# A change to a kernel

A Trainium2 kernel in Tile. Each change is traced through the code before it is run; then its result is given, and at the end why.

## The inputs

From the reference program:

~~~python
D_MODEL = 2048
BATCH = 1
SEQ = 256
DEPTH = 1
MEM_LEN = 256
RMS_EPS = 1e-6
MLSTM_HEADS = 4
MLSTM_WIDTH = D_MODEL // 2
MLSTM_V_DIM = MLSTM_WIDTH // MLSTM_HEADS
MLSTM_QK_DIM = MLSTM_V_DIM // 2
MLSTM_QK_WIDTH = MLSTM_HEADS * MLSTM_QK_DIM
MLSTM_CHUNK = 64
GATE_SOFTCAP = 15.0
RWKV_WIDTH = D_MODEL // 2
RWKV_HEAD = 64
RWKV_HEADS = RWKV_WIDTH // RWKV_HEAD
RWKV_DECAY_RANK = 64
RWKV_A_RANK = 64
RWKV_GATE_RANK = 160
RWKV_GN_EPS = 64e-5
MLSTM_COLS = (MLSTM_QK_WIDTH, MLSTM_QK_WIDTH, MLSTM_WIDTH, MLSTM_WIDTH, MLSTM_HEADS, MLSTM_HEADS)
RWKV_COLS = (RWKV_WIDTH, RWKV_WIDTH, RWKV_WIDTH, RWKV_DECAY_RANK, RWKV_A_RANK, RWKV_GATE_RANK)
MLSTM_TOTAL = sum(MLSTM_COLS)
RWKV_TOTAL = sum(RWKV_COLS)
GATE_TOTAL = 2 * D_MODEL
IN_COLS = MLSTM_TOTAL + RWKV_TOTAL + GATE_TOTAL
XATTN_HEADS = 4
XATTN_HEAD_DIM = 128
XATTN_WIDTH = XATTN_HEADS * XATTN_HEAD_DIM
D_FF = 4 * D_MODEL
CONV_WIDTH = 3
kernel_name = "hybrid_mlstm_rwkv7_gated_xattn_convffn"
~~~

The reference program's inputs, by name, type and shape:

~~~text
x: float32 [1, 256, 2048]
mem: float32 [1, 256, 2048]
mix_pre_norm: float32 [1, 2048]
w_in: float32 [1, 2048, 10536]
mlstm_b_i: float32 [1, 4]
mlstm_b_f: float32 [1, 4]
mlstm_head_norm: float32 [1, 1024]
rwkv_mu: float32 [1, 3360]
rwkv_w0: float32 [1, 1024]
rwkv_w_up: float32 [1, 64, 1024]
rwkv_a0: float32 [1, 1024]
rwkv_a_up: float32 [1, 64, 1024]
rwkv_g_up: float32 [1, 160, 1024]
rwkv_k_k: float32 [1, 1024]
rwkv_k_a: float32 [1, 1024]
rwkv_r_k: float32 [1, 16, 64]
rwkv_ln_g: float32 [1, 1024]
rwkv_ln_b: float32 [1, 1024]
w_branch_a: float32 [1, 1024, 2048]
w_branch_b: float32 [1, 1024, 2048]
w_mix_out: float32 [1, 2048, 2048]
mix_post_norm: float32 [1, 2048]
xattn_pre_norm: float32 [1, 2048]
mem_norm: float32 [1, 2048]
xattn_wq: float32 [1, 2048, 512]
xattn_wkv: float32 [1, 2048, 1024]
xattn_wo: float32 [1, 512, 2048]
xattn_post_norm: float32 [1, 2048]
ffn_pre_norm: float32 [1, 2048]
ffn_w_up: float32 [1, 2048, 16384]
ffn_conv_w: float32 [1, 3, 16384]
ffn_conv_b: float32 [1, 16384]
ffn_w_down: float32 [1, 8192, 2048]
ffn_post_norm: float32 [1, 2048]
~~~

## The kernel

This version passes the check below. Parts that the changes do not touch are left out, as marked.

~~~python
import math
from contextlib import ExitStack
import numpy as np
import concourse.bass as bass
import concourse.tile as tile
from concourse import mybir
F32 = mybir.dt.float32
F32R = mybir.dt.float32r
AF = mybir.ActivationFunctionType
ALU = mybir.AluOpType
AX = mybir.AxisListType
P = 128
D = 2048
S = 256
# ... lines 15 to 20 left out
_COLS = [
    ("mixg", 16), ("xg", 16), ("mg", 16), ("fg", 16), ("hn", 8), ("mu", 27),
    ("a0", 8), ("w0", 8), ("kk", 8), ("ka", 8), ("rk", 8), ("lng", 8), ("lnb", 8),
# ... lines 24 to 52 left out
class Spread:
# ... lines 54 to 71 left out
    def add(self, gen, chain=0, phase=0, back=False, ahead_of=None, free=False):
        s = {"gen": gen, "done": False, "gap": chain, "next": self.tick + phase, "free": free}
        if ahead_of in self.back:
            self.back.insert(self.back.index(ahead_of), s)
        else:
            (self.chains if chain else self.back if back else self.bulk).append(s)
        return s
# ... lines 79 to 95 left out
    def patience(self, s, n):
        for _ in range(n):
# ... lines 98 to 113 left out
def _layer(ctx, tc, nc, d, dbg):
    act, dve = Meter(nc.scalar, 200.0, 0.83), Meter(nc.vector, 70.0, 1.04)
    pool, pe, sp = nc.gpsimd, nc.tensor, nc.sync
    side = Spread(act, dve)
    cp = ctx.enter_context(tc.tile_pool(name="cp", bufs=1))
    wp = ctx.enter_context(tc.tile_pool(name="wp", bufs=4))
    mp = ctx.enter_context(tc.tile_pool(name="mp", bufs=1))
    pp = ctx.enter_context(tc.tile_pool(name="pp", bufs=4, space=bass.MemoryType.PSUM))
# ... lines 122 to 129 left out
    def C(name, tag, shape=None, dt=F32):
        return mp.tile(shape or [P, S], dt, tag=tag, bufs=1, name=name)
    def small(name, shape, bufs=2):
        return mp.tile(shape, F32, tag="sm_" + name, bufs=bufs, name=name)
    def acc(name, shape=None):
        return pp.tile(shape or [P, 512], F32, tag="acc", bufs=4, name=name)
    def aux(name, shape=None):
        return pp.tile(shape or [P, 512], F32, tag="aux", bufs=4, name=name)
    def mm(out, lhsT, rhs, start=True, stop=True):
        pe.matmul(out, lhsT, rhs, start=start, stop=stop, skip_group_check=True)
    def keep_warm(n):
        q = aux("warm", [P, P])
        for _ in range(n):
# ... lines 143 to 148 left out
    up = C("up", "bg0", [P, 1024])
    def pcol(n, i=0, w=1):
        return par[:, PC[n] + i:PC[n] + i + w]
    def ccol(n, w, o=0):
        return con[:, CC[n] + o:CC[n] + o + w]
    ident = ccol("id", 128)
    E2 = [slice(0, 64), slice(64, 128)]
# ... lines 156 to 162 left out
    bf = C("bf", "ysb0", [P, P])
    pool.memset(bf, 0.0)
    for e in range(2):
        pool.memset(bf[E2[e], e * 64:e * 64 + 64], 1.0)
    pool.tensor_copy(bones, bf)
    seg = C("seg", "m1")
# ... lines 169 to 172 left out
    def rstd_of(out, ss, n, eps=EPS):
        v = small("var", [P, 8])[:, 0:out.shape[1]]
        dve.tensor_scalar(v, ss, 1.0 / n, eps, op0=ALU.mult, op1=ALU.add)
# ... lines 176 to 179 left out
    def split(hi, lo, src):
        act.copy(hi, src)
        dve.tensor_sub(lo, src, hi)
    def split_gain(hi, lo, src, g):
        act.activation(hi, src, AF.Identity, scale=g)
        dve.scalar_tensor_tensor(lo, src, g, hi, op0=ALU.mult, op1=ALU.subtract)
    def bc(ap, n):
        return ap.unsqueeze(1).broadcast_to((ap.shape[0], n, ap.shape[1]))
    class Stat:
# ... lines 189 to 193 left out
        def start(self):
            self.acc = C(self.name, self.tag, [P, 2, S])
        def square(self):
            return C("sq", f"{self.sq}{self.n % 2}", [P, 2, S])
        def add(self, src):
            if self.n == 0:
                self.start()
                act.activation(self.acc, src, AF.Square)
            else:
                q = self.square()
                act.activation(q, src, AF.Square)
                dve.tensor_add(self.acc, self.acc, q)
            self.n += 1
        def fold(self):
            dve.tensor_add(self.acc[:, 0], self.acc[:, 0], self.acc[:, 1])
        def ones_of(self, vs, start=False, stop=False):
            if start:
                self.q = aux("stb", [P, S])
            for i, v in enumerate(vs):
                mm(self.q, ones.broadcast_to((P, P)), v, start=start and i == 0, stop=stop and i + 1 == len(vs))
        def last(self):
            self.rb = cp.tile([P, S], F32, tag="strb", bufs=1, name=self.name + "_b")
            act.activation(self.rb, self.q, AF.Ln, scale=1.0 / D, bias=epsc)
            act.activation(self.rb, self.rb, AF.Exp, scale=-0.5)
            self.done = True
        def column(self):
            q = aux("st", [P, 2])
# ... lines 221 to 224 left out
        def row(self):
            q = aux("stb", [P, S])
            for t in range(2):
                mm(q[:, t * P:(t + 1) * P], self.rc[:, t:t + 1].broadcast_to((P, P)), ident)
            return q
        def column_of_sums(self, n=1):
            self.fold()
            for _ in range(n):
# ... lines 233 to 235 left out
            for _ in range(n):
                yield
            self.done = True
        def early_column(self):
            self.fold()
            for _ in range(5):
# ... lines 242 to 249 left out
    def block(kind, srcs, xs, evac, before=None, cols=512, pool_=None, pre=None, bankwise=False, tail=0):
# ... lines 251 to 255 left out
    class Feed:
# ... lines 257 to 275 left out
                    r = wp.tile(list(s.shape), F32, tag="raw", bufs=4, name="raw")
# ... lines 277 to 288 left out
        def hi(self, upto):
            while self.ns <= min(upto, len(self.src) - 1):
                self.dma(self.ns)
                r = self.raw[self.ns]
                wh = self.staged("wh", r, self.ns)
                nc.scalar.copy(wh, r)
                self.st[self.ns] = [wh, None]
                self.ns += 1
        def first(self):
            r, wh, wl = self.raw.pop(0), self.staged("wh", self.src[0], 0), self.staged("wl", self.src[0], 0)
            nc.vector.tensor_copy(wh[:, 0], r[:, 0])
            for kj in range(2):
                x_split(0, kj)
                if kj:
                    nc.scalar.copy(wh[:, 1], r[:, 1])
                nc.vector.tensor_sub(wl[:, kj], r[:, kj], wh[:, kj])
            self.st[0] = [wh, wl]
            self.ns = self.nl = 1
        def lo(self, upto):
            self.hi(upto)
            while self.nl <= min(upto, len(self.src) - 1):
                r = self.raw.pop(self.nl)
                wl = self.staged("wl", r, self.nl)
                nc.vector.tensor_sub(wl, r, self.st[self.nl][0])
                self.st[self.nl][1] = wl
                self.nl += 1
    def halves(banks, wx, first, last, g):
        wh, wl, xh, xl = wx
        c = slice(g * S, (g + 1) * S)
        for t in range(2):
            o, r = banks[g][:, t], slice(t * P, t * P + P)
            mm(o, xh[:, r], wh[:, c], start=(first and t == 0), stop=False)
            mm(o, xl[:, r], wh[:, c], start=False, stop=False)
            mm(o, xh[:, r], wl[:, c], start=False, stop=last)
    def tm_products(o, t, c, wx, first, last):
        wh, wl, xh, xl = wx
        t = slice(t // P * P, t // P * P + P)
        c = slice(c, c + o.shape[1])
        mm(o, xh[:, t], wh[:, c], start=first, stop=False)
        mm(o, xl[:, t], wh[:, c], start=False, stop=False)
        mm(o, xh[:, t], wl[:, c], start=False, stop=last)
# ... lines 330 to 342 left out
    def run():
        order = visits()
        feed = Feed([("xv" if b is xv else b["kind"], s) for b, c0, c1 in order for s in b["srcs"][c0:c1]])
# ... lines 346 to 351 left out
        for b, c0, c1 in order:
            if c0 == 0:
# ... lines 354 to 359 left out
                for _ in range(n):
# ... lines 361 to 366 left out
                if b["bankwise"]:
                    b["apart"] = aux("fm", [P, S])
            banks, nm, k = b["banks"], b["cols"] // P, b["k"]
            nk = sum(s.shape[1] for s in b["srcs"])
            srcs, tail = b["srcs"][c0:c1], []
# ... lines 372 to 375 left out
            for ci, s in enumerate(srcs):
                if b["pre"]:
                    b["pre"](ci, feed)
# ... lines 379 to 384 left out
                wh, wl = feed.st.pop(i)
                for kj in range(s.shape[1]):
                    xh, xl = b["xs"](k) if kj else ahead
                    first, last = k == 0, k == nk - 1
                    if b["kind"] == "fm":
                        steps = []
                        for m in range(nm):
                            o = banks[m // 2][:, m % 2]
                            a, c = wh[:, kj, m * P:(m + 1) * P], wl[:, kj, m * P:(m + 1) * P]
# ... lines 394 to 404 left out
                    elif b is xv:
                        for g in range(2):
                            halves(banks, (wh[:, kj], wl[:, kj], xh, xl), first, last, g)
                    else:
                        for g, o in enumerate(banks):
                            n = o.shape[1]
                            tm_products(o, g * P * n // b["cols"], g * n % b["cols"], (wh[:, kj], wl[:, kj], xh, xl),
# ... lines 412 to 419 left out
            if nt:
# ... lines 421 to 430 left out
                for g, o in enumerate(banks):
                    if b["kind"] == "tm":
                        for si, (wh, wl, xh, xl) in enumerate(steps):
                            if b is xv:
                                halves(banks, (wh, wl, xh, xl), False, si == n - 1, g)
                            else:
                                tm_products(o, g * P * 512 // b["cols"], g * 512 % b["cols"], (wh, wl, xh, xl), False,
# ... lines 438 to 440 left out
                    else:
# ... lines 442 to 444 left out
                        for ti, (si, m) in enumerate(turns):
                            if g and ti == 2 * n - 2:
                                b["mid"](banks)
                            wh, wl, xh, xl = steps[si]
                            c = slice((g * 2 + m) * P, (g * 2 + m + 1) * P)
                            q = b["apart"] if g and m else o[:, m]
                            mm(q, wh[:, c], xh, start=ti == 0 or (bool(g and m) and si == 0), stop=False)
                            mm(q, wh[:, c], xl, start=False, stop=False)
                            mm(q, wl[:, c], xh, start=False, stop=si == n - 1)
# ... lines 454 to 472 left out
    def x_split(c, j):
        split_gain(hh[:, c * 2 + j], hl[:, c * 2 + j], xq[c][:, j], pcol("mixg", c * 2 + j))
# ... lines 475 to 479 left out
    def pre_r0(ci, feed):
        if ci == 0:
# ... lines 482 to 486 left out
        if ci + 3 < 8:
            x_piece(ci + 3)
        else:
            for c in range((ci - 5) * 2, (ci - 5) * 2 + 2):
                st0.add(xq[c])
        if ci == 4:
            sp.dma_start(con, d["con"])
    def pre_sm(ci, feed):
        if ci == 0:
            sp.dma_start(up[0:64], d["w_up"])
        if ci == 1:
            sp.dma_start(up[64:128], d["a_up"])
    M, tasks = {}, {}
    flip = [0]
    def PR():
        flip[0] += 1
        if flip[0] % 2:
            M["pr"] = C("pr", "bg1", [P, 2, 2, S])
        return M["pr"][:, 1 - flip[0] % 2]
    def shiftmix(out, pr, mi, rows=slice(0, P)):
        act.activation(out[rows], pr[rows], AF.Copy, scale=om[rows, mi:mi + 1])
        dve.scalar_tensor_tensor(out[rows, 1:S], pr[rows, 0:S - 1], pcol("mu", mi)[rows], out[rows, 1:S],
                                 op0=ALU.mult, op1=ALU.add)
    def statistic():
        dve.tensor_scalar(om, pcol("mu", 0, 27), -1.0, 1.0, op0=ALU.mult, op1=ALU.add)
        dve.tensor_scalar(oka, pcol("ka", 0, 8), -1.0, 1.0, op0=ALU.mult, op1=ALU.add)
# ... lines 513 to 516 left out
    def sm_evac(ps):
        s1, s2 = T2("smw"), C("smr", "mt1", [P, 2, 96])
        pool.memset(s2, 0.0)
        for t in range(2):
            r = st0.rc[:, t:t + 1]
            act.activation(s1[:, t], ps[t][:, 0:256], AF.Copy, scale=r)
            act.activation(s2[:, t, 0:36], ps[t][:, 256:292], AF.Copy, scale=r)
            act.activation(s2[:, t, 64:68], ps[t][:, 292:296], AF.Copy, scale=r)
        for _ in range(3):
            yield
        pr, p2 = aux("smT", [P, 2, S]), aux("smT", [P, S])
        for j in range(2):
            for t in range(2):
                pe.transpose(pr[:, j, t * P:(t + 1) * P], s1[:, t, j * P:(j + 1) * P], ident)
        for t in range(2):
            pe.transpose(p2[0:96, t * P:(t + 1) * P], s2[:, t], ident)
        wa, gl = C("wa", "m0"), T2("gl")
        gl0, gl1 = gl[:, 0], gl[:, 1]
        shiftmix(wa, pr[:, 0], 24)
        shiftmix(gl0, pr[:, 1], 25)
        yield
        shiftmix(gl1, p2, 26, slice(0, 32))
        R = [T2("rows") for _ in range(4)]
        M["rows"] = R
        tasks["gates"] = side.add(gates(), chain=1)
        act.copy(R[0][0:4, 0], p2[32:36])
        act.copy(R[0][0:4, 1], p2[64:68])
        act.activation(wa[0:64], wa[0:64], AF.Tanh)
        tasks["smr"] = side.add(sm_rest(wa, gl0, gl1), back=True)
        yield
    def sm_rest(wa, gl0, gl1):
        hid = [C("xw", "mt1", dt=F32R), C("xa", "mt0", dt=F32R)]
        uh, ul = U("uh", [P, 2, 1024], F32R), C("ul", "au0", [P, 1024], F32R)
        for i, h in enumerate(hid):
            act.copy(h[E2[i]], wa[E2[i]])
            dve.tensor_sub(h[E2[1 - i]], wa[E2[i]], h[E2[i]])
# ... lines 553 to 560 stand in the diff
        for _ in range(4):
            yield
        for p2 in range(4):
            qs = [aux("zwa", [P, 2, S]) for _ in range(2)]
            cs = [slice((p2 * 2 + j) * P, (p2 * 2 + j + 1) * P) for j in range(2)]
            for i in range(2):
                for j in range(2):
                    mm(qs[i][:, j], uh[:, i, cs[j]], hid[i], start=(j == 0), stop=False)
            for j in range(2):
                for i in range(2):
                    mm(qs[i][:, j], ul[E2[i], cs[j]], hid[i][E2[i]], start=False)
            for i, (name, bias) in enumerate(outs):
                for j in range(2):
                    p = p2 * 2 + j
                    act.activation(M[name][:, p], qs[i][:, j], AF.Sigmoid, bias=pcol(bias, p))
                yield
        act.activation(gl0, gl0, AF.Sigmoid)
        act.activation(gl1[0:32], gl1[0:32], AF.Sigmoid)
        M["gl"] = gl0, gl1
        yield
    cols = cp.tile([P, 8, 4], F32, name="cols")
    enm = cp.tile([P, 2, 4], F32, name="enm")
    IS, YQ, YF = 6, 2, 2
    CI = {(0, 0): 0, (0, 1): 1, (0, 2): 2, (0, 3): 3, (1, 2): 4, (1, 3): 5}
    id4 = cp.tile([4, 4], F32R, name="id4")
    def gates():
        act.copy(id4, con[0:4, 0:4])
        RT = M["rows"]
        R = [RT[i // 2][0:4, i % 2] for i in range(8)]
        R4 = [r.rearrange("p (c t) -> p c t", c=4) for r in R]
        dve.tensor_scalar(R[0], R[0], pcol("bi")[0:4], None, op0=ALU.add)
        dve.tensor_scalar(R[1], R[1], pcol("bf")[0:4], None, op0=ALU.add)
        act.activation(RT[0][0:4], RT[0][0:4], AF.Tanh, scale=1.0 / CAP)
        yield
        tables("natural_log_exp_and_others")
        act.activation(R[2], R[1], AF.Exp, scale=-CAP)
        dve.tensor_scalar(R[0], R[0], CAP, None, op0=ALU.mult)
        dve.tensor_scalar(R[3], R[2], 1.0, None, op0=ALU.add)
# ... lines 599 to 603 left out
        dve.scalar_tensor_tensor(R[4], R[4], -1.0, R[5], op0=ALU.mult, op1=ALU.add)
        yield
        dve.tensor_tensor_scan(R[5], seg[0:4], R[4], 0.0, op0=ALU.mult, op1=ALU.add)
        dve.tensor_scalar(R[2], seg[0:4], 1.0, 1e30, op0=ALU.subtract, op1=ALU.mult)
# ... lines 608 to 628 left out
            for c in range(4):
                if c < dq:
                    dve.tensor_scalar(csr[dq][:, c], cl4[:, c], wsum[:, c, dq:dq + 1], None, op0=ALU.add)
                elif c < 2 * (dq // 2) + 2:
                    pool.tensor_copy(csr[dq][:, c], cl4[:, c])
            yield
        for _ in range(4):
            yield
        fl = lambda v: v.rearrange("p c t -> p (c t)")
        q8 = aux("gcol", [P, 8, 4])
        for i, (v, h) in enumerate(((cl4, 0), (csr[1], 0), (csr[2], 0), (csr[3], 0), (csr[2], 1), (csr[3], 1),
                                    (m4, 0), (m4, 1))):
            pe.transpose(q8[:, i], fl(v)[:, h * P:(h + 1) * P], con[0:4, 0:4])
        dve.tensor_copy(cols, q8)
        act.activation(enm, cols[:, 6:8], AF.Exp, scale=-1.0)
        yield
        pw = U("pw", [P, 4, 384])
        M["pw"] = pw
        g2 = T2("g2", dt=F32R)
# ... lines 648 to 659 stand in the diff
                    o = jt * 256 + dq * 64 - jt * 128
                    dve.tensor_scalar(pw[:, h, o:o + 64], q[:, j, dq * 64:(dq + 1) * 64], cols[:, ci, h:h + 1], 0.0,
                                      op0=ALU.subtract, op1=ALU.max)
                yield
        for h in range(4):
            act.activation(pw[:, h], pw[:, h], AF.Exp, scale=-1.0)
        for o in (0, 256):
            for e in range(2):
                v = pw[E2[e], :, o + e * 64:o + e * 64 + 64]
                dve.tensor_mul(v, v, bc(ccol("im", 64)[E2[e]], 4))
            pool.memset(pw[E2[1], :, o:o + 64], 0.0)
        yield
    pce = cp.tile([P, 8, 4], F32, name="pce")
    def r_evac(hf):
        def gen(ps):
            if hf == 0:
                yield from statistic()
                M["rr"] = U("rr")
# ... lines 678 to 686 left out
    def k_evac(hf):
        def gen(ps):
            if hf == 0:
                M["KR"] = big("KR", [P, 8, 4, 2, 64])
                M["BK"] = big("BK", [P, 8, 4, 2, 64])
            kr = M["BK"].rearrange("p a c s t -> p a (c s t)")
# ... lines 693 to 705 left out
    def k_group(p0):
        yield from side.patience(tasks["smr"], 60)
        KR, BK, at, lw, rr = M["KR"], M["BK"], M["at"], M["lw"], M["rr"]
        ss = slice(p0, p0 + 2)
# ... lines 710 to 715 left out
        else:
            kt = [C("kt", f"au{i}", [P, 2, 2, S]) for i in range(2)]
            k2, kk, nr, ep = (kt[i // 2][:, i % 2] for i in range(4))
        kr = BK.rearrange("p a c s t -> p a (c s t)")[:, ss, 0:S]
        f8 = lambda v: v.rearrange("p a (c t) -> p (a c) t", c=4)
        KR8, BK8 = (v[:, ss].rearrange("p a c s t -> p (a c) s t") for v in (KR, BK))
        cum = lw[:, ss]
        for j in range(2):
            dve.tensor_tensor_scan(cum[:, j], seg, cum[:, j], 0.0, op0=ALU.mult, op1=ALU.add)
        for j in range(2):
            act.activation(kk[:, j], kr[:, j], AF.Identity, scale=pcol("kk", p0 + j))
# ... lines 727 to 734 left out
        for j in range(2):
            act.activation(k2[:, j], at[:, p0 + j], AF.Identity, scale=pcol("ka", p0 + j), bias=oka[:, p0 + j:p0 + j + 1])
        dve.tensor_mul(kk, kk, nr)
        dve.tensor_mul(KR8[:, :, 1], f8(rr[:, ss]), f8(ep))
        dve.scalar_tensor_tensor(KR8[:, :, 0, 1:64], f8(kk)[:, :, 1:64], -1.0, f8(ep)[:, :, 0:63],
                                 op0=ALU.mult, op1=ALU.mult)
        dve.tensor_scalar(KR8[:, :, 0, 0], f8(kk)[:, :, 0], -1.0, None, op0=ALU.mult)
# ... lines 742 to 747 left out
        for e in range(2):
            dve.tensor_mul(BK8[E2[e], :, e], f8(kk)[E2[e]], f8(nr)[E2[e]])
            dve.tensor_mul(BK8[E2[e], :, 1 - e], f8(k2)[E2[e]], f8(nr)[E2[e]])
        yield
        for j in range(2):
            dve.scalar_tensor_tensor(rr[:, p0 + j], rr[:, p0 + j], pcol("rk", p0 + j), k2[:, j], op0=ALU.mult, op1=ALU.mult)
        yield
    def head_sums(name, v):
        h, l = T2("hsh", dt=F32R), T2("hsl", dt=F32R)
        yield
        split(h, l, v)
        for _ in range(4):
            yield
        q = aux(name, [P, 2, S])
        for j in range(2):
            mm(q[:, j], bones, h[:, j], stop=False)
            mm(q[:, j], bones, l[:, j], start=False)
        return q
    def inverses():
        yield from side.patience(tasks["k"], 60)
        KR, BK = M["KR"], M["BK"]
        flat = lambda v: v.rearrange("p a b -> p (a b)")
        L = C("L", "au0", [P, 32, 32])
        pool.memset(L, 0.0)
        pool.memset(flat(L)[:, 0:1024:33], 1.0)
# ... lines 773 to 784 stand in the diff
            dve.scalar_tensor_tensor(o, v[:, :, 32:64], ccol("bd", 1, 32), o, op0=ALU.mult, op1=ALU.add)
            yield
        A = C("A", "au1", [P, 32, 32])
        dve.transpose(flat(A), flat(comp))
        yield
        tmp = C("tmp", "bg0", [P, 1024])
        for j in range(31):
            n = j + 1, 31 - j
            o = tmp[:, 0:n[0] * n[1]].rearrange("p (r i) -> p r i", r=n[0])
            dve.tensor_tensor(o, L[:, 0:j + 1, j].unsqueeze(2).broadcast_to((P,) + n),
                              A[:, j, j + 1:32].unsqueeze(1).broadcast_to((P,) + n), op=ALU.mult)
            dve.tensor_add(L[:, 0:j + 1, j + 1:32], L[:, 0:j + 1, j + 1:32], o)
            if j % 2:
                yield
        M["cmt"] = U("cmt", [P, 2, 32, 32])
        dve.transpose(flat(M["cmt"][:, 0]), flat(L))
        Lt = C("Lt", "au1", [P, 32, 32])
        act.copy(Lt, L.rearrange("p c i -> p i c"))
        yield
# ... lines 804 to 807 left out
    def start_rwkv():
        if M.get("inv") and ("v", 0) in M and ("v", 1) in M and "r" not in tasks:
            tasks["r"] = side.add(rwkv(), chain=GAP, phase=4)
    def v_evac(hf):
        def gen(ps):
# ... lines 813 to 822 left out
            for _ in range(4):
                yield
            qs = [aux("vt", [P, 4, 128]) for _ in range(2)]
            for t in range(2):
                for j in range(4):
                    pe.transpose(qs[t][:, j], M["vT"][:, hf * 4 + j, t * P:(t + 1) * P], ident)
            for t in range(2):
                act.copy(M["vt"][:, t, hf * 512:(hf + 1) * 512], qs[t])
# ... lines 831 to 835 left out
    def bonus(hf):
        yield from side.patience(tasks["k"], 60)
        M["bv"] = M["vT"]
        for g in range(2):
            p0 = hf * 4 + g * 2
            q = yield from head_sums("bon", M["rr"][:, p0:p0 + 2])
            dve.tensor_mul(M["bv"][:, p0:p0 + 2], q, M["vT"][:, p0:p0 + 2])
# ... lines 843 to 845 left out
    def rwkv():
        KR, BK, vt, cmt = M["KR"], M["BK"], M["vt"], M["cmt"]
# ... lines 848 to 850 left out
        H = range(2)
        heads = [(hf, j, e) for hf in H for j in range(4) for e in H]
        bg = [C("bg", f"bg{hf}", [P, 2, 512]) for hf in H]
        bkt = [bg[hf][:, 0].rearrange("p (j t) -> p j t", j=4) for hf in H]
        gx = [C("gx", f"gx{hf}", [P, 512]) for hf in H]
        gr = [[v.rearrange("p (e j t) -> p e j t", e=2, j=4) for v in (bg[hf][:, 1], gx[hf])] for hf in H]
        au = [C("au", f"au{hf}", [P, 2, 2, 4, 64]) for hf in H]
        ab, uv = [v[:, 0] for v in au], [v[:, 1] for v in au]
        m0, m1 = [C("m", f"m{i}", [P, 2, 4, 32]) for i in H]
        quart = [[slice(e * 64 + b * 32, e * 64 + b * 32 + 32) for e in H] for b in H]
        mt = [C("mt", f"mt{hf}", [P, 4, 64]) for hf in H]
        ysb = [None, None]
        def gram(c, hf):
            qs = [aux("gram", [P, 4, 128]) for _ in H]
            for j in range(4):
                for e in H:
                    mm(qs[e][:, j], flat(BK[E2[e], hf * 4 + j, c]), flat(KR[E2[e], hf * 4 + j, c]))
            def evac():
                for e in H:
                    dve.tensor_mul(ab[hf][:, e], qs[e][:, :, 0:64], bc(sm, 4))
                    dve.tensor_mul(gr[hf][c % 2][:, e], qs[e][:, :, 64:128], bc(im, 4))
            return evac
        def turn(q, c, hf, js):
            for j in js:
                pe.transpose(q[:, j - js[0]], flat(BK[:, hf * 4 + j, c]), ident)
# ... lines 876 to 884 left out
        def values(c):
            for hf in H:
                v = vt[E2[c % 2], c // 2, hf * 512:(hf + 1) * 512].rearrange("p (j e v) -> p e j v", j=4, e=2)
                for e in H:
                    act.copy(uv[hf][E2[1 - e], e], v[:, e])
        def carried(c):
            for hf in H:
                for e in H:
                    act.copy(ab[hf][E2[e], e], KR[E2[e], hf * 4:hf * 4 + 4, c, 0])
                    act.copy(uv[hf][E2[e], e], T[hf][E2[e]])
        def quarter(name, c, js, more):
            q = aux(name, [P, 512])
# ... lines 897 to 899 left out
        def level1(q, v, more):
            for hf, j, e in heads:
                mm(v[quart[1][e], hf, j], ab[hf][quart[0][e], e, j, 32:64], m0[quart[0][e], hf, j])
            def evac():
                act.copy(m1[quart[1][0]], v[quart[1][0]])
                dve.tensor_copy(m1[quart[1][1]], v[quart[1][1]])
                if more:
                    act.copy(flat(bkt[1][:, 0:2]), q[:, 256:512])
# ... lines 908 to 918 left out
        for c in range(4):
            more = c < 3
            if c % 2 == 0:
                ysb = [C(f"ysb{hf}", f"ysb{hf}", [P, 8, 64]) for hf in H]
            q, v = quarter("lv2", c, (2, 3), more)
            x = aux("X", [P, 2, 4, 64])
            for hf, j, e in heads:
                r = slice(0, P) if c else E2[1 - e]
                mm(x[E2[e], hf, j], ab[hf][r, e, j], uv[hf][r, e, j])
# ... lines 928 to 932 left out
            for hf in H:
                for e in H:
                    r = quart[0][e]
                    dve.tensor_copy(mt[hf][r, :, 32:64], v[r, hf])
                    act.copy(uv[hf][E2[e], e], x[E2[e], hf])
            if more:
                act.copy(flat(bkt[1][:, 2:4]), q[:, 256:512])
# ... lines 940 to 948 left out
            q = aux("U", [P, 2, 4, 64])
            ev = []
            if more:
                qb = aux("bkt", [P, 4, 128])
                turn(qb, c, 0, (0, 1, 2, 3))
                ev.append(gram(c + 1, 1))
            for hf, j, e in heads:
                mm(q[E2[e], hf, j], mt[hf][E2[e], j], uv[hf][E2[e], e, j])
            for hf in H:
                act.copy(uv[hf][E2[0], 0], q[E2[0], hf])
                dve.tensor_copy(uv[hf][E2[1], 1], q[E2[1], hf])
            if more:
                act.copy(bkt[0], qb)
# ... lines 962 to 967 left out
            if more:
                lv1 = quarter("lv1", c + 1, (0, 1), c + 1 < 3)
                q = aux("Tn", [P, 2, 4, 64])
                for hf, j, e in heads:
                    mm(q[E2[e], hf, j], bkt[hf][:, j, e * 64:e * 64 + 64], uv[hf][:, e, j])
            qy = aux("Y", [P, 2, 4, 64])
            for hf, j, e in heads:
                mm(qy[E2[e], hf, j], gr[hf][c % 2][:, e, j], uv[hf][:, e, j], start=(hf == 0 and j == 0), stop=(c == 0))
            if c:
                for hf, j, e in heads:
                    mm(qy[E2[e], hf, j], KR[E2[e], hf * 4 + j, c, 1], T[hf][E2[e], j], start=False)
# ... lines 979 to 987 left out
            cr = E2[c % 2]
            for hf in H:
                ye = ysb[hf].rearrange("p (a b) v -> p b a v", b=2)
                for e in H:
                    act.copy(ye[cr, e], qy[E2[e], hf])
# ... lines 993 to 1004 left out
        tasks["hb"] = side.add(hb_split(), back=True)
    def norm(ysb, sqs):
        for hf, y in enumerate(ysb):
            mean = small("gm", [P, 8])
            dve.tensor_reduce(mean, y, axis=AX.X, op=ALU.add)
            dve.tensor_scalar(mean, mean, -1.0 / 64, None, op0=ALU.mult)
# ... lines 1011 to 1014 left out
        for hf in range(2):
# ... lines 1016 to 1020 left out
        for hf, y in enumerate(ysb):
            dve.tensor_mul(y, y, rs[hf].unsqueeze(2).broadcast_to((P, 8, 64)))
        yield
    def turned(tt, ysb):
        for hf in range(2):
            side.need(tasks["bon", hf])
        qs = [aux("yT", [P, 4, 128]) for _ in range(2)]
        for hf, y in enumerate(ysb):
            for j in range(4):
                pe.transpose(qs[hf][:, j], y[:, j * 2:j * 2 + 2].rearrange("p a b -> p (a b)"), ident)
        for hf in range(2):
            for j in range(4):
                p = hf * 4 + j
                o = M["bv"][:, p, tt * P:(tt + 1) * P]
                dve.scalar_tensor_tensor(o, qs[hf][:, j], pcol("lng", p), o, op0=ALU.mult, op1=ALU.add)
        yield
    def q_evac(i):
        def gen(ps):
# ... lines 1039 to 1042 left out
            for g in range(2):
# ... lines 1044 to 1046 left out
                else:
                    dve.scalar_tensor_tensor(o, ps[g], 128 ** -0.5, bc(st0.rb, 2), op0=ALU.mult, op1=ALU.mult)
                yield
            if i == 1:
                side.need(tasks["gates"])
                for h2 in range(2):
                    qs = [aux("sc", [P, 384]) for _ in range(2)]
                    for h in (h2 * 2, h2 * 2 + 1):
                        for jt in range(2):
                            mm(qs[h % 2][:, jt * 256:jt * 256 + 256 - jt * 128], qk[:, 4 + h, jt * 128:(jt + 1) * 128],
                               qk[:, h, jt * 128:256])
                    for h in (h2 * 2, h2 * 2 + 1):
                        dve.tensor_mul(M["pw"][:, h], M["pw"][:, h], qs[h % 2])
# ... lines 1060 to 1069 left out
    def o_evac(n):
        def gen(ps):
# ... lines 1072 to 1074 left out
            for t in range(2):
                act.activation(M["so"][:, t, n * 512:(n + 1) * 512], ps[t], AF.Sigmoid, scale=st0.rc[:, t:t + 1])
            yield
            if n == 1:
                tasks["ml"] = side.add(mlstm(), chain=6)
# ... lines 1080 to 1083 left out
    def mlstm():
# ... lines 1085 to 1088 left out
        for t in range(2):
            js = [0] if t == 0 else [0, 1]
            qd = aux("den", [P, 4])
# ... lines 1092 to 1096 left out
            qn = [aux("num", [P, 2, 256]) for _ in range(2)]
            for h in range(4):
                for i, jt in enumerate(js):
# ... lines 1100 to 1115 left out
            for h in range(4):
                o = so[:, t, h * 256:(h + 1) * 256]
                dve.scalar_tensor_tensor(o, qn[h // 2][:, h % 2], r[:, h:h + 1], o, op0=ALU.mult, op1=ALU.mult)
# ... lines 1119 to 1121 left out
        for k4 in range(2):
            qs = [aux("haT", [P, 2, S]) for _ in range(2)]
            for j in range(4):
                for t in range(2):
                    k = k4 * 4 + j
                    pe.transpose(qs[j // 2][:, j % 2, t * P:(t + 1) * P], so[:, t, k * P:(k + 1) * P], ident)
            for j in range(4):
                k = k4 * 4 + j
                split_gain(ha[0][:, k], ha[1][:, k], qs[j // 2][:, j % 2], pcol("hn", k))
            yield
    def hb_split():
        need_ha()
        gl0, gl1 = M["gl"]
        gup = [C("gup", f"au{i}", [P, 2, 512]) for i in range(2)]
        for i, w in enumerate(gup):
            sp.dma_start(w[:, 0], d["g_up"][0:128, i * 512:i * 512 + 512])
            sp.dma_start(w[0:32, 1], d["g_up"][128:160, i * 512:i * 512 + 512])
        hb = [U(f"hb{i}", dt=F32R) for i in range(2)]
        M["hb"] = hb
        gs, g3 = T2("gs", dt=F32R), C("g3", "m0", dt=F32R)
        split(gs[:, 0], gs[:, 1], gl0)
        act.copy(g3[0:32], gl1[0:32])
        dve.tensor_sub(g3[32:64], gl1[0:32], g3[0:32])
# ... lines 1145 to 1151 stand in the diff
                split(wh[:, 0], wl, w[:, 0])
                act.copy(wh[0:32, 1], w[0:32, 1])
                dve.tensor_sub(wh[64:96, 1], w[0:32, 1], wh[0:32, 1])
# ... lines 1155 to 1173 stand in the diff
            M["sg", i, cb] = sg
            for g in range(2):
                dve.tensor_mul(sg[g], ps[g], bc(st0.rb, 2))
                act.activation(sg[g], sg[g], AF.Sigmoid)
                yield
        return gen
    def br_evac(i, cb):
        def gen(ps):
            sg = M["sg", i, cb]
            if cb == 0 and i == 0:
                M["pa"] = [U("pa0"), U("pa1")]
            if cb == 0 and i == 1:
                M["mg"] = [big("mgh", dt=F32R), big("mgl", dt=F32R)]
            for g in range(2):
                s2 = slice(cb * 4 + g * 2, cb * 4 + g * 2 + 2)
                pa = M["pa"][cb // 2][:, (cb % 2) * 4 + g * 2:(cb % 2) * 4 + g * 2 + 2]
                if i == 0:
                    dve.tensor_mul(pa, ps[g], sg[g])
                else:
                    dve.tensor_mul(sg[g], ps[g], sg[g])
                    dve.tensor_add(sg[g], sg[g], pa)
                    split(M["mg"][0][:, s2], M["mg"][1][:, s2], sg[g])
                yield
        return gen
    def y_evac(b, st, key, gname):
        def gen(ps):
# ... lines 1200 to 1202 left out
            def carry(g, js=(0, 1), src=None):
                for j in js:
                    m = (b % 2) * 4 + g * 2 + j
                    act.activation(z[:, m], ps[g][:, j] if src is None else src, AF.Copy, scale=pcol(gname, b * 4 + g * 2 + j))
# ... lines 1207 to 1213 left out
    def y_last(b, st, key, gname):
        def carry(src, m):
            act.activation(M[key][b // 2][:, (b % 2) * 4 + m], src, AF.Copy, scale=pcol(gname, b * 4 + m))
# ... lines 1217 to 1219 left out
        def mid(ps):
            M["sql"] = C("sql", "bg0", [P, 2, S])
# ... lines 1222 to 1237 left out
    class Residual:
        def __init__(self, st, key, st2, hi, lo, gname, early):
# ... lines 1240 to 1242 left out
            self.task = side.add(self.run(), chain=2 if early else 0)
        def run(self):
            st, key, hi, lo, gname = self.a
            z, xr = M[key], M["xr"]
            for _ in range(10):
# ... lines 1248 to 1257 left out
            def parts(i, js=(0, 1)):
                for j in js:
                    k = i * 2 + j
                    act.activation(hi[:, k], part(xr, i)[:, j], AF.Identity, scale=pcol(gname, k))
                for j in js:
                    k = i * 2 + j
                    dve.scalar_tensor_tensor(lo[:, k], part(xr, i)[:, j], pcol(gname, k), hi[:, k],
                                             op0=ALU.mult, op1=ALU.subtract)
# ... lines 1266 to 1268 left out
            def add(i):
                dve.tensor_add(part(xr, i), part(xr, i), part(z, i))
            if self.early:
                yield
            a, x = part(z, 0), part(xr, 0)
# ... lines 1274 to 1283 left out
            for i in range(1, 8):
# ... lines 1285 to 1292 left out
                if self.early:
                    self.st2.add(part(xr, i - 1))
                    if i == 7:
                        self.st2.add(part(xr, 7))
                        self.stats = side.add(self.st2.early_column(), chain=1, free=True)
                elif i == 6:
                    self.stats = side.add(self.squares(), chain=1)
                yield
        def squares(self):
            for i in range(8):
                self.st2.add(part(M["xr"], i))
                yield
            for _ in range(2):
                yield
            yield from self.st2.finish(2)
        def wait(self, n):
            for _ in range(n):
# ... lines 1310 to 1321 left out
    for hf in range(2):
        block("fm", W("w_in", 2 + hf), xs0, k_evac(hf))
    for hf in range(2):
# ... lines 1325 to 1334 left out
    def need_hb():
        side.need(tasks["r"])
        side.need(tasks["hb"])
    sty = Stat("sty")
    stm = Stat("stm", "ysb0")
    def mem_prep():
        M["mh"], M["ml"] = hT("mh"), hT("ml")
        ts = []
        for c in range(10):
            if c % 2 == 0 and c < 8:
                ts.append(C("mem", f"bg{c // 2 % 2}", [P, 4, S]))
                sp.dma_start(ts[c // 2], d["mem"][:, c * 2:c * 2 + 4])
            if c >= 2:
                t = ts[c // 2 - 1][:, c % 2 * 2:c % 2 * 2 + 2]
                for j in range(2):
                    k = c * 2 - 4 + j
                    split_gain(M["mh"][:, k], M["ml"][:, k], t[:, j], pcol("mg", k))
# ... lines 1352 to 1354 left out
    def start_mem():
        tasks["mem"] = side.add(mem_prep(), chain=3)
    def gated(i, cb, before):
        xs = lambda k: (M[("ha", "hb")[i]][0][:, k], M[("ha", "hb")[i]][1][:, k])
# ... lines 1359 to 1370 left out
    def load_x():
        M["xr"] = [U("xr0"), U("xr1")]
        for i in range(2):
            sp.dma_start(M["xr"][i], d["x"][:, i * 8:i * 8 + 8])
# ... lines 1375 to 1388 left out
    def kx_evac(ps):
        M["kT"] = [T2("kT") for _ in range(2)]
# ... lines 1391 to 1393 left out
    def qx_evac(ps):
        M["qT"] = [T2("qT") for _ in range(2)]
        for g in range(2):
            act.copy(M["qT"][g], ps[g])
        tasks["sm"] = side.add(stagger([softmax(h) for h in range(4)]), chain=1, free=True)
        yield
    def vx_half(ps, g):
        if g == 0:
            M["xv"] = C("xv", "bg0", [P, 2, 512])
# ... lines 1403 to 1407 left out
        live, left = [], list(gens)
# ... lines 1409 to 1423 left out
    def softmax(h):
        qT, kT = M["qT"], M["kT"]
        q = aux("xsc", [P, 2, S])
# ... lines 1427 to 1432 left out
        if h == 0:
            yield from M["res"].wait(4)
            M["spr"] = C("spr", "bg1", [P, 2, 2, S])
            M["sx"] = small("sx", [P, 2, 2], bufs=1)
            for i, sc in enumerate((128 ** -0.5, -128 ** -0.5)):
                dve.tensor_scalar(M["sx"][:, i], stx.rc, sc, None, op0=ALU.mult)
# ... lines 1439 to 1442 left out
        for t in range(2):
            act.activation(pr[:, t], q[:, t], AF.Exp, scale=sx[:, 0, t:t + 1], bias=mx[:, t:t + 1], accum_out=ps_[:, t:t + 1])
        dve.reciprocal(ps_, ps_)
        for t in range(2):
            dve.tensor_scalar(pr[:, t], pr[:, t], ps_[:, t:t + 1], None, op0=ALU.mult)
        for _ in range(3):
            yield
        q = aux("xpT", [P, 2, S])
        for t in range(2):
            for mt in range(2):
                pe.transpose(q[:, mt, t * P:(t + 1) * P], pr[:, t, mt * P:(mt + 1) * P], ident)
        if h % 2 == 0:
            M["pTs", h // 2] = C("pT", f"au{h // 2}", [P, 2, 2, S])
        M["pT", h] = M["pTs", h // 2][:, h % 2]
        act.copy(M["pT", h], q)
        yield
    def xo():
        M["oT"] = U("oT", [P, 2, 4, S], F32R)
        for h2 in range(2):
            q = aux("xo", [P, 2, S])
            for j in range(2):
                h = h2 * 2 + j
                for mt in range(2):
                    mm(q[:, j], M["xv"][:, mt, h * P:(h + 1) * P], M["pT", h][:, mt], start=(mt == 0), stop=(mt == 1))
            split(M["oT"][:, 0, h2 * 2:h2 * 2 + 2], M["oT"][:, 1, h2 * 2:h2 * 2 + 2], q)
# ... lines 1468 to 1477 left out
        after, mid, gen = y_last(b, st3, "z2", "xpostg")
# ... lines 1479 to 1482 left out
    def start_ffn():
        M["cv"] = C("cv", "ysb0", [P, 4, P])
# ... lines 1485 to 1491 left out
            M["ac"].append(big("ac") if n < 2 else U("ac"))
        return M["ac"][k // 16][:, k % 16] if k < 32 else M["ac"][2 + (k - 32) // 8][:, (k - 32) % 8]
    def fu_evac(b):
        def gen(ps):
            us = [C("us", f"bg{g}", [P, 2, S]) for g in range(2)]
            tt = [[C("tg", f"m{j}") for j in range(2)], [C("tu", f"mt{j}") for j in range(2)]]
            cv = M["cv"]
            def base(i):
                for j in range(2):
                    f = i * 64 + b * 2 + j
                    act.activation(tt[i][j], us[i][:, j], AF.Identity, scale=cv[:, 2, f:f + 1], bias=cv[:, 3, f:f + 1])
            def taps(i):
                for j in range(2):
                    f = i * 64 + b * 2 + j
                    o, u = tt[i][j], us[i][:, j]
                    dve.scalar_tensor_tensor(o[:, 1:S], u[:, 0:S - 1], cv[:, 1, f:f + 1], o[:, 1:S],
                                             op0=ALU.mult, op1=ALU.add)
                    dve.scalar_tensor_tensor(o[:, 2:S], u[:, 0:S - 2], cv[:, 0, f:f + 1], o[:, 2:S],
# ... lines 1510 to 1516 stand in the diff
            dve.tensor_mul(us[1], ps[1], bc(stf.rb, 2))
            yield
            base(1)
            taps(0)
            yield
            for j in range(2):
                act.activation(tt[0][j], tt[0][j], AF.Gelu_apprx_tanh)
            taps(1)
            yield
            for j in range(2):
                dve.tensor_mul(actile(b * 2 + j), tt[0][j], tt[1][j])
            yield
        return gen
    def fu_xs(b):
        def xs(k):
            if b == 31 and k == 12:
                asplit(0)
                asplit(2)
# ... lines 1535 to 1537 left out
    for b in range(32):
        fu = block("fm", W("w_fu", b), fu_xs(b), fu_evac(b),
              before=start_ffn if b == 0 else None, pool_=aux if b == 2 else acc)
# ... lines 1541 to 1543 left out
    def asplit(k):
        if k not in M["as"]:
            n = k // 2
            if k == 126:
                a = C("as", "bg0", [P, 1024], F32R)
# ... lines 1549 to 1552 left out
            for j in range(2):
                split(a[:, j], b_[:, j], actile((k + j) % 64))
                M["as"][k + j] = (a[:, j], b_[:, j])
        return M["as"][k]
    def ax(n):
        def xs(k):
            kk = n * 64 + k
            if kk == 58:
                side.need(fu["task"])
            if kk == 24:
                load_gain()
            if kk == 80:
                tables("natural_log_exp_and_others")
            if k % 2 == 0:
                asplit(kk)
                if kk + 2 < 128 and (k < 62 or n == 0):
                    asplit(kk + 2)
            return M["as"].pop(kk)
        return xs
    def x_tokens():
        M["xt"] = []
# ... lines 1574 to 1586 stand in the diff
    def fd_evac(n):
        def gen(ps):
            if n:
                z = mp.tile([P, 2, 1024], F32, tag="hT", bufs=2, name="z3")
            else:
                z = U("z3", [P, 2, 1024])
            M["z3", n] = z
            if n == 0:
                M["ssq"], M["rco"] = small("ssq", [P, 2, 4], bufs=1), small("rco", [P, 2], bufs=1)
            ssq, rco = M["ssq"], M["rco"]
            def squares(g):
                jk = T2("jk", [P, 512])
                act.activation(jk, ps[g], AF.Square, accum_out=ssq[:, g // 2, n * 2 + g % 2:n * 2 + g % 2 + 1])
            def gain(g):
                c = slice(g % 2 * 512, g % 2 * 512 + 512)
                dve.tensor_mul(z[:, g // 2, c], ps[g], M["gain"][:, n * 1024 + c.start:n * 1024 + c.stop])
            def before_last(t):
                ss = M["sso"] = small("sso", [P, 1], bufs=2)
                dve.tensor_reduce(ss, ssq[:, t, 0:3], axis=AX.X, op=ALU.add)
                dve.tensor_scalar(ss, ss, 1.0 / D, EPS, op0=ALU.mult, op1=ALU.add)
            def finish(t):
                r = rco[:, t:t + 1]
                act.activation(r, ssq[:, t, 3:4], AF.Ln, scale=1.0 / D, bias=M["sso"])
                act.activation(r, r, AF.Exp, scale=-0.5)
            def result(t, c):
                f = slice(c % 2 * 512, c % 2 * 512 + 512)
                x, z_ = M["xt"][c // 2][:, t, f], M["z3", c // 2][:, t, f]
                if t and c == 0:
                    diag = C("diag", "ysb0", [P, P])
                    act.activation(diag, ident, AF.Copy, scale=rco[:, t:t + 1])
                    mm(M["sum"], diag, z_, start=False)
                    act.copy(x, M["sum"])
                else:
                    dve.scalar_tensor_tensor(x, z_, rco[:, t:t + 1], x, op0=ALU.mult, op1=ALU.add)
# ... lines 1621 to 1640 left out
            M["sum"] = aux("sum")
            mm(M["sum"], ident, M["xt"][0][:, 1, 0:512], stop=False)
# ... lines 1643 to 1649 left out
    for n in range(2):
        block("tm", W("w_fd", n), ax(n), fd_evac(n), cols=1024, pool_=acc if n else aux,
# ... lines 1652 to 1669 left out
def prepare(i):
# ... lines 1671 to 1694 left out
    put("lnb", _ptile(f["rwkv_ln_b"][0]))
# ... lines 1696 to 1730 left out
~~~

## The check

Each version is built for the chip and then run in the instruction-level simulator with its race detector on. The run must end, and the outputs must be finite and agree with the reference within bounds. A version can fail by a data race, a semaphore race, a deadlock, NaN or inf, wrong values, a read of memory that it has not written, or a refusal by the build. The simulator fills memory that was never written with NaN and refuses most reads of bytes that still belong to an earlier tile. Tile gives a tile its slot at its first write; tiles of one tag take their slots in the order in which the code first writes them, while other ready work may be reordered; a deadlock over slots is found when the kernel is built. The race detector takes semaphore waits and drains, with what follows from them, as order. Queue order serves between TensorE's matmuls and transposes, except in the row-tile case below; on another engine it does not order a compute instruction's write after an earlier compute instruction's read, whatever the distance. It also counts as data races, when nothing orders them, two engines on one PSUM bank and 32-partition quadrant, reads included; two matmuls from different row tiles of one tiling mode into one bank and quadrant; and two Pool instructions in which different Q7 cores both read or both write the same 16 partitions, the cores being counted from each operand's start partition. A wait on an engine's compute instruction covers its earlier compute instructions. Most reads of SBUF or PSUM bytes last written under another tensor's name are refused, padding included.

## Change 1, to the kernel above

~~~diff
--- before.py
+++ after.py
@@ -553,8 +553,12 @@
             act.copy(uh[E2[i], i], up[E2[i]])
             yield
             act.copy(uh[E2[1 - i], i], up[E2[i]])
-            dve.tensor_sub(ul[E2[i]], up[E2[i]], uh[E2[i], i])
-            yield
+            yield
+        ud = C("ud", "au1", [P, 1024], F32R)
+        act.copy(ud, up)
+        yield
+        dve.tensor_sub(ul, up, ud)
+        yield
         outs = [("lw", "w0"), ("at", "a0")]
         for name, bias in outs:
             M[name] = U(name)
@@ -648,12 +652,13 @@
         split(g2[0:4, 0], g2[0:4, 1], R[6])
         for _ in range(4):
             yield
-        for h2 in range(2):
-            q = aux("gbc", [P, 2, S])
+        qs = [aux("gbc", [P, 2, S]) for _ in range(2)]
+        for h2, q in enumerate(qs):
             for j in range(2):
                 sel = id4[:, h2 * 2 + j:h2 * 2 + j + 1].broadcast_to((4, P))
                 mm(q[:, j], sel, g2[0:4, 0], stop=False)
                 mm(q[:, j], sel, g2[0:4, 1], start=False)
+        for h2, q in enumerate(qs):
             for j in range(2):
                 h = h2 * 2 + j
                 for (jt, dq), ci in CI.items():
@@ -773,12 +778,14 @@
         comp = C("comp", "bg0", [P, 32, 32])
         for hc in range(4):
             hf, c0 = hc // 2, hc % 2 * 2
-            q = aux("gramA", [P, 2, 4, 64])
-            for ci in range(2):
-                for j in range(4):
-                    for e in range(2):
-                        p = hf * 4 + j
-                        mm(q[E2[e], ci, j], KR[E2[e], p, c0 + ci, 0], BK[E2[e], p, c0 + ci, e])
+            if hc % 2 == 0:
+                qs = [aux("gramA", [P, 2, 4, 64]) for _ in range(2)]
+                for c in range(4):
+                    for j in range(4):
+                        for e in range(2):
+                            p = hf * 4 + j
+                            mm(qs[c // 2][E2[e], c % 2, j], KR[E2[e], p, c, 0], BK[E2[e], p, c, e])
+            q = qs[hc % 2]
             o = comp[:, :, hc * 8:hc * 8 + 8].rearrange("p s u -> p u s")
             v = q.rearrange("p a j s -> p (a j) s")
             dve.tensor_scalar(o, v[:, :, 0:32], ccol("bd", 1), None, op0=ALU.mult)
@@ -1145,7 +1152,7 @@
         act.copy(g3[64:96], gl1[0:32])
         yield
         yield
-        for p2 in range(4):
+        for p2 in range(0, 4, 2):
             if p2 % 2 == 0:
                 w = gup[p2 // 2]
                 wh, wl = C("gwh", "bg0", [P, 2, 512], F32R), C("gwl", "bg1", [P, 512], F32R)
@@ -1155,19 +1162,22 @@
                 act.copy(wh[32:64, 1], w[0:32, 1])
                 for _ in range(4):
                     yield
-            s2 = slice(p2 * 2, p2 * 2 + 2)
-            q = aux("zg", [P, 2, S])
-            for j in range(2):
-                c = slice(p2 % 2 * 256 + j * P, p2 % 2 * 256 + j * P + P)
-                mm(q[:, j], wh[:, 0, c], gs[:, 0], stop=False)
-                mm(q[:, j], wh[:, 0, c], gs[:, 1], start=False, stop=False)
-                mm(q[:, j], wl[:, c], gs[:, 0], start=False, stop=False)
-                mm(q[:, j], wh[0:96, 1, c], g3[0:96], start=False)
-            for j in range(2):
+            qs = [aux("zg", [P, 2, S]) for _ in range(2)]
+            for j in range(4):
+                c = slice(j * P, j * P + P)
+                q = qs[j // 2][:, j % 2]
+                mm(q, wh[:, 0, c], gs[:, 0], stop=False)
+                mm(q, wh[:, 0, c], gs[:, 1], start=False, stop=False)
+                mm(q, wl[:, c], gs[:, 0], start=False, stop=False)
+                mm(q, wh[0:96, 1, c], g3[0:96], start=False)
+            for j in range(4):
                 p = p2 * 2 + j
-                dve.scalar_tensor_tensor(M["bv"][:, p], M["bv"][:, p], pcol("lnb", p), q[:, j], op0=ALU.add, op1=ALU.mult)
-            split(hb[0][:, s2], hb[1][:, s2], M["bv"][:, s2])
-            yield
+                dve.scalar_tensor_tensor(M["bv"][:, p], M["bv"][:, p], pcol("lnb", p), qs[j // 2][:, j % 2],
+                                         op0=ALU.add, op1=ALU.mult)
+                if j % 2:
+                    s2 = slice(p - 1, p + 1)
+                    split(hb[0][:, s2], hb[1][:, s2], M["bv"][:, s2])
+                    yield
     def gate_evac(i, cb):
         def gen(ps):
             sg = [T2("sg") for _ in range(2)]
@@ -1510,7 +1520,7 @@
                                              op0=ALU.mult, op1=ALU.add)
             if b == 0:
                 yield from M["res"].wait(30)
-                side.add(x_tokens(), chain=8)
+                side.add(x_tokens(), chain=16)
             dve.tensor_mul(us[0], ps[0], bc(stf.rb, 2))
             yield
             base(0)
@@ -1574,13 +1584,14 @@
         for f in range(4):
             if f % 2 == 0:
                 M["xt"].append(U("xt", [P, 2, 1024]))
+            qs = [aux("xt", [P, 4, P]) for _ in range(2)]
             for t in range(2):
-                q = aux("xt", [P, 4, P])
                 for j in range(4):
                     k = f * 4 + j
-                    pe.transpose(q[:, j], M["xr"][k // 8][:, k % 8, t * P:(t + 1) * P], ident)
-                act.copy(M["xt"][f // 2][:, t, f % 2 * 512:f % 2 * 512 + 512], q.rearrange("p a b -> p (a b)"))
-                yield
+                    pe.transpose(qs[t][:, j], M["xr"][k // 8][:, k % 8, t * P:(t + 1) * P], ident)
+            for t in range(2):
+                act.copy(M["xt"][f // 2][:, t, f % 2 * 512:f % 2 * 512 + 512], qs[t].rearrange("p a b -> p (a b)"))
+            yield
     def load_gain():
         M["gain"] = mp.tile([P, D], F32, tag="hT", bufs=2, name="gain")
         sp.dma_start(M["gain"], d["fpg"].partition_broadcast(P))
~~~

### Trace

1. Hunks in order.
 - `sm_rest`: the two half-partition subtractions into `ul` go. A new `ud` (tag `au1`, [P,1024], F32R) is written by `act.copy(ud, up)`, then one full `tensor_sub(ul, up, ud)`.
 - `gates`: both `gbc` banks are filled before either is read.
 - `inverses`: `gramA` banks are filled in pairs at `hc` 0 and 2.
 - `hb_split`: `range(0, 4, 2)`, two `zg` banks per pass, four column blocks.
 - `fu_evac`: `x_tokens` has chain 16 instead of 8.
 - `x_tokens`: two `xt` banks per `f`, four yields instead of eight.

2. `sm_rest` values. The old code gave `ul[E2[i]] = up[E2[i]] - uh[E2[i], i]`, and `uh[E2[i], i]` is `act.copy` of `up[E2[i]]` into F32R. `ud` is the same copy with the same output dtype over all 128 partitions, so `ud[E2[i]]` equals `uh[E2[i], i]`. The new `ul` holds the same numbers. Its readers are `ul[E2[i], cs[j]]`, all inside the written range.

3. Are the bytes written? `up` rows 0-63 come from `sp.dma_start(up[0:64], d["w_up"])` and rows 64-127 from `up[64:128]`, both in `pre_sm`, ahead of `sm_evac`. `ud` is written whole before the subtraction reads it. The ScalarE copy, the VectorE subtraction and the TensorE read are tracked under their own tile names, so semaphores order them. Both VectorE inputs start at partition 0, so no quadrant difference arises.

4. Does tag `au1` have room, and can its order close a cycle? `ud` is 4096 bytes; `au` in `rwkv` is [P,2,2,4,64], also 4096 bytes on `au1`, so the slot does not grow. Later printed users include `kt`, `A`, `Lt`. `k_group` opens with `side.patience(tasks["smr"], 60)`, and `inverses` waits on `tasks["k"]`, so `kt` and `A` come after. `ud`'s release needs only the subtraction, which needs `ul`'s slot `au0`, as before. Tiles in lines 599-628 are left out; nothing printed puts one on `au1`.

5. `gates`. `qs` holds two aux tiles of [P,2,256] fp32, 2048 bytes each, one bank each. For h2=0, j=0 a `stop=False` start matmul and a `start=False` one complete; j=1 then starts in the same bank. As the Trainium skill's PSUM page states, a `first_mm` clears bits and not data, and j=0's sum is already complete. The same holds for h2=1 in its own bank. `sel` indices run 0,1 then 2,3, unchanged. The reading loop rebinds `q` from `enumerate(qs)`, so h=2,3 read `qs[1]`.

6. `inverses`. At hc=0, hf=0: c=0,1 go to `qs[0]` slots 0,1 and c=2,3 to `qs[1]` slots 0,1. The old hc=1 had c0=2, ci=0,1, the same. At hc=2, hf=1 gives p=4..7; hc=3 reads `qs[1]` with hf=1 contents. `hf` is set before the fill. Each bank holds 2*4*64 = 512 fp32 = 2048 bytes.

7. Do row tiles collide here? e=0 reads partitions 0-63 and writes 0-63; e=1 reads 64-127 and writes 64-127. Two row tiles never touch the same quadrant of one bank, since the output is `qs[c // 2][E2[e], ...]`. Each product is one matmul with start, on disjoint columns, so cleared bits lose nothing.

8. `hb_split`. p2=0 takes `gup[0]`, p=0..3; p2=2 takes `gup[1]`, p=4..7. Old columns `p2 % 2 * 256 + j*P` were 0,128,256,384; new `j*P` for j=0..3 match. Bank j//2, half j%2: [P,256] each. All four matmuls of one j finish before the next j's start. At j=1 `s2` is p-1..p+1 = 0:2; at j=3, 2:4; in the second pass 4:6 and 6:8. Every `hb` pair is written once, after both `bv` columns.

9. Lifetimes there: `gwh`/`gwl` on `bg0`/`bg1` get the products of all four of their column blocks before the second pass allocates again. Yields per pass are 4+2, total 12; the old total in the loop was 5+1+5+1 = 12. The `mem` tiles on the same tags come only after `hb_split` has ended, through `need_hb` and `start_mem`.

10. `x_tokens`. k = f*4+j covers 0..15. `qs[t]` is [P,4,128], one bank. The `xt` destinations are unchanged. Could it read `xr` before a residual add? Old f began at tick 16f (two steps of 8); new f begins at 16f. The t=1 transposes move up 8 ticks but touch the same k columns that t=0 already read then. U allocations of `xt` stay at f=0 and f=2, ticks 0 and 32, before and after.

11. Deadlock over aux, 4 slots. Each changed place now holds two tiles. A cycle needs a held tile whose release depends on a later aux tile. `gbc` is released by VectorE subtract/max into `pw`; `gramA` by writes into `comp`; `zg` by writes to existing `bv`; `xt` by copies into `xt`. None of these readers takes another aux tile. Remaining direct dependence of these readers is on first-write slots of `pw`, `comp` and `xt`: `comp` follows `up` on `bg0`, whose readers are the `uh` copies, `act.copy(ud, up)` and the subtraction, none needing PSUM. For `pw` and `xt` the body of `U` is left out; the first tile of each pair already waited on that slot, and only one more bank waits with it.

12. Bank conflicts between engines: the two banks of a pair are separate tiles, and two live tiles never share a bank. Within one bank writer and reader of the same tile are tracked, so TensorE finishes before VectorE or ScalarE reads.

13. Weighing. Indices, dtypes, shapes and starts all reproduce the old values. The riskiest new access is `ud` on `au1`; its order against `kt` is closed by `side.patience(tasks["smr"], 60)`. The residual risk is a slot cycle through `U` or an unseen `au1` user. The forecast is that the version passes.

Verdict before the run: it passes the check (chance of passing: 87 in 100).

### Result

The version passed the check.

## Why change 1 passed

A near version deadlocked:

~~~text
DeadlockException: Deadlock detected!
Tile wh_1299 (needed by I-1300, InstTensorCopy from kernel.py::294) is waiting for a slot of tag 'wh' (without tag= or offset=, a tile's tag is its name) of pool 'wp' (bufs=4); all of that tag's slots are held by wh_1086, wh_1127, wh_1185, wh_1219.
Tile gbc_1260 (needed by I-1265, InstMatmult from kernel.py::139) is waiting for a slot of tag 'aux' of pool 'pp' (bufs=4); all of that tag's slots are held by gbc_1259, zwa_1238, zwa_1239, zwa_1240.
[cut]
~~~

From that version to this one:

~~~diff
--- before.py
+++ after.py
@@ -565,19 +565,18 @@
         for _ in range(4):
             yield
-        for p4 in range(2):
-            qs = [[aux("zwa", [P, 2, S]) for _ in range(2)] for _ in range(2)]
-            cs = [slice((p4 * 4 + j) * P, (p4 * 4 + j + 1) * P) for j in range(4)]
+        for p2 in range(4):
+            qs = [aux("zwa", [P, 2, S]) for _ in range(2)]
+            cs = [slice((p2 * 2 + j) * P, (p2 * 2 + j + 1) * P) for j in range(2)]
             for i in range(2):
-                for j in range(4):
-                    mm(qs[j // 2][i][:, j % 2], uh[:, i, cs[j]], hid[i], start=(j % 2 == 0), stop=False)
-            for j in range(4):
+                for j in range(2):
+                    mm(qs[i][:, j], uh[:, i, cs[j]], hid[i], start=(j == 0), stop=False)
+            for j in range(2):
                 for i in range(2):
-                    mm(qs[j // 2][i][:, j % 2], ul[E2[i], cs[j]], hid[i][E2[i]], start=False)
-            for j2 in range(2):
-                for i, (name, bias) in enumerate(outs):
-                    for j in range(2):
-                        p = p4 * 4 + j2 * 2 + j
-                        act.activation(M[name][:, p], qs[j2][i][:, j], AF.Sigmoid, bias=pcol(bias, p))
-                    yield
+                    mm(qs[i][:, j], ul[E2[i], cs[j]], hid[i][E2[i]], start=False)
+            for i, (name, bias) in enumerate(outs):
+                for j in range(2):
+                    p = p2 * 2 + j
+                    act.activation(M[name][:, p], qs[i][:, j], AF.Sigmoid, bias=pcol(bias, p))
+                yield
         act.activation(gl0, gl0, AF.Sigmoid)
         act.activation(gl1[0:32], gl1[0:32], AF.Sigmoid)
~~~

The riskiest place is the four `aux` slots shared by `gates()` and `sm_rest`. `qs = [aux("gbc", [P, 2, S]) for _ in range(2)]` emits both banks' matmuls before any read. `sm_rest` yields between its sigmoids, so `gates()` can be emitted between a `zwa` fill and its evacuation. Here `zwa` opens two tiles per `p2`, and two plus two `gbc` make four, which fits.

The near version differs only in the `zwa` loop: four tiles per `p4`, evacuated over four yields. The message shows three `zwa` tiles and `gbc_1259` holding all four slots, while `gbc_1260` waits in a matmul.

The rest of the cycle is likely, since the message is cut. Block matmuls behind `gbc_1260` on TensorE would free a `wh` slot; `wh_1299` waits for one; the sigmoids that would free the `zwa` tiles stand behind that copy on ScalarE. The deciding rule, tiles open together across interleaved generators against `bufs=4`, comes from the message and from `acc`/`aux` in the code. The `bufs=4` of `wp` matters too. The build gave no program, so nothing reached a chip.

The trace in hindsight. The value and index checks hold, but the risk nearest to failure was passed over. Step 11 tests for a cycle too narrowly: "None of these readers takes another aux tile" does not rule one out, since a release can depend on a later aux tile indirectly. In the near version the `zwa` readers are plain sigmoids that take no aux tile, yet it deadlocked, likely through engine order and the `wh` slots. The step counted two tiles per changed place and never added the two open `zwa` tiles to the two `gbc`: 2 + 2 = 4 of 4. Step 13 named `ud` on `au1` as riskiest; the evidence points to `aux`. Steps 4 and 11 rested on left-out lines (599-603, 608-628 and the body of `U`; step 4 wrongly counts the printed lines 604-607 as left out). The pass settles both doubts for the build: no slot cycle through `U` or an unseen `au1` user.

To carry over. When a change opens PSUM tiles in pairs before reading them, add the tiles that interleaved generators can hold open on the same tag, and follow their readers through engine order and other full tags such as `wh`, not only through direct PSUM needs.
